# A change to a kernel

A Trainium2 kernel in raw Bass. Each change is traced through the code before it is run; then its result is given, and at the end why.

## The inputs

From the reference program:

~~~python
D_MODEL = 1024
BATCH = 1
SEQ = 512
DEPTH = 2
DEC_BATCH = 8
DEC_SEQ = 1
PAST_LEN = 4096
PAGE_SIZE = 128
MIX_WIDTH = D_MODEL
A_WIDTH = MIX_WIDTH // 2
B_WIDTH = MIX_WIDTH - A_WIDTH
HEAD_DIM = 128
A_HEADS = A_WIDTH // HEAD_DIM
B_HEADS = B_WIDTH // HEAD_DIM
CONV_W = 4
CHUNK = 64
ROPE_BASE = 10000.0
EPS = 1e-6
L2_EPS = 1e-6
FF_RAW = -(-8 * D_MODEL // 3)
D_FF = -(-FF_RAW // 256) * 256
IN_SIZES = (3 * A_WIDTH, A_WIDTH, A_HEADS, A_HEADS, B_WIDTH, B_WIDTH, B_WIDTH, B_WIDTH)
IN_WIDTH = sum(IN_SIZES)
kernel_name = "hybrid_gdn_retention_decoder_step"
_drawn_inputs = setup_inputs
def setup_inputs(seed: int = 0) -> dict:
    key = jax.random.key(seed)
    ks = jax.random.split(key, 20)
    f32 = jnp.float32
    nrm = lambda k, s, sc: jax.random.normal(k, s, f32) * sc
    return {
        "x_prompt": nrm(ks[0], (BATCH, SEQ, D_MODEL), 1.0),
        "x_sample": nrm(ks[1], (DEC_BATCH, DEC_SEQ, D_MODEL), 1.0),
        "state_conv": nrm(ks[2], (DEPTH, DEC_BATCH, CONV_W - 1, 3 * A_WIDTH), 1.0),
        "state_gdn": nrm(ks[3], (DEPTH, DEC_BATCH, A_HEADS, HEAD_DIM, HEAD_DIM), 0.5),
        "state_ret": nrm(ks[4], (DEPTH, DEC_BATCH, B_HEADS, HEAD_DIM, HEAD_DIM), 1.0),
        "w_in": nrm(ks[5], (DEPTH, D_MODEL, IN_WIDTH), D_MODEL ** -0.5),
        "conv_w": nrm(ks[6], (DEPTH, CONV_W, 3 * A_WIDTH), CONV_W ** -0.5),
        "a_log": jnp.log(jax.random.uniform(ks[7], (DEPTH, A_HEADS), f32, 1.0, 16.0)),
        "dt_bias": nrm(ks[8], (DEPTH, A_HEADS), 0.1),
        "gdn_norm_w": 1.0 + nrm(ks[9], (DEPTH, HEAD_DIM), 0.02),
        "ret_norm_w": 1.0 + nrm(ks[10], (DEPTH, HEAD_DIM), 0.02),
        "w_out": nrm(ks[11], (DEPTH, MIX_WIDTH, D_MODEL), MIX_WIDTH ** -0.5),
        "norm_mix_pre": 1.0 + nrm(ks[12], (DEPTH, D_MODEL), 0.02),
        "norm_mix_post": 1.0 + nrm(ks[13], (DEPTH, D_MODEL), 0.02),
        "norm_ffn_pre": 1.0 + nrm(ks[14], (DEPTH, D_MODEL), 0.02),
        "norm_ffn_post": 1.0 + nrm(ks[15], (DEPTH, D_MODEL), 0.02),
        "w_gate_up": nrm(ks[16], (DEPTH, D_MODEL, 2 * D_FF), D_MODEL ** -0.5),
        "w_down": nrm(ks[17], (DEPTH, D_FF, D_MODEL), D_FF ** -0.5),
    }
def setup_inputs(seed=0):
    import zlib
    import numpy as np
    out = dict(_drawn_inputs(seed))
    spreads = {}
    factors = {}
    for name, (base, spread) in spreads.items():
        noise = np.random.default_rng([zlib.crc32(name.encode()), seed]).standard_normal(out[name].shape)
        drawn = base * np.exp(spread * noise) if base else spread * noise
        out[name] = __import__('jax').numpy.asarray(drawn.astype(out[name].dtype))
    for name, factor in factors.items():
        out[name] = (out[name] * factor).astype(out[name].dtype)
    return out
~~~

## The kernel

This version passes the check below. Parts that the changes do not touch are left out, as marked.

~~~python
import math
import concourse.bass as bass
import numpy as np
from concourse import mybir
from contextlib import ExitStack
def trunk(nc, xT, w_slabs, w_ba, w_rows, dt_bias, a_log, conv_hist, state_gdn, state_ret, c_f32, c_rope,
          c_mask, yT, conv_tail, gdn_prompt, ret_prompt, gdn_sample, ret_sample, a_tmp, x_tmp):
    fp32 = mybir.dt.float32
    fp32r = mybir.dt.float32r
    bf16 = mybir.dt.bfloat16
    ALU = mybir.AluOpType
    ACT = mybir.ActivationFunctionType
    P = 128
    KT = 8
    H = 4
    NB = 8
    CW = 4
    QKV = 3 * H
    FT = 22
# ... lines 20 to 22 left out
    NC = 4
    SEQ = NC * P
    HALF = 2 * P
    NBH = NB // 2
    HC = HALF + NBH
# ... lines 28 to 33 stand in the diff
    NG = NC + NB
    NS, NW = 2, 3
# ... lines 36 to 38 left out
    C_ID, C_ONE, C_LE, C_GT = 0, P, 2 * P, 3 * P
    C_GQ = 4 * P
    C_GV = C_GQ + NC * H
    C_GQ2 = C_GV + NC * H
    C_GEND = C_GQ2 + NC * H
# ... lines 44 to 50 stand in the diff
    R_RN = R_GN + 1
    NR = R_RN + 1
    WIN = CW - 1 + SEQ
# ... lines 54 to 57 left out
    with ctx:
        def sb(name, shape, dt=fp32):
            return ctx.enter_context(nc.sbuf_tensor(name, shape, dt))
# ... lines 61 to 63 left out
        cf = sb("cf", [P, NCF])
        mask = sb("mask", [P, LEVELS, P], bf16)
# ... lines 66 to 79 left out
        beta = sb("beta", [P, NG, H])
# ... lines 81 to 85 left out
        c2 = sb("c2", [P, NC, H])
# ... lines 87 to 92 stand in the diff
        tailT = sb("tailT", [P, QKV, TAIL])
        oD = sb("oD", [P, 2 * H, NB])
        sqd = sb("sqd", [P, 2 * H, NB])
# ... lines 96 to 99 left out
        dn = sb("dn", [P, 2 * H, NB])
# ... lines 101 to 109 left out
        G_F = H * 2 * HC
        U = H * P
        HF = 2 * HC
# ... lines 113 to 117 left out
        A0 = UP0 + 4 * HF
        def at(name, where, off, shape, dt=fp32):
            return nc.alloc_sbuf_tensor_at(name, shape, dt, offset=where + 4 * off)
# ... lines 121 to 130 left out
        vT = at("vT", A0, o, [P, H, SEQ])
# ... lines 132 to 135 left out
        qT = at("qT", A0, o, [P, H, SEQ])
        o += H * SEQ
        rT = at("rT", A0, o, [P, QKV, SEQ])
        MT = at("MT", A0, o, [P, NC, H, P])
        wT = at("wT", A0, o, [P, NC, H, P])
        PT = at("PT", A0, o + NC * U, [P, NC, H, P])
        Xinv = at("Xinv", A0, o + 2 * NC * U, [P, NC, H, P])
        Ab = at("Ab", A0, o + 2 * NC * U, [P, NC, H, P])
        kc = at("kc", A0, o + 2 * NC * U, [P, NC, H, P])
        o += QKV * SEQ
        gatesB = at("gatesB", A0, o, [P, H, 2, HC])
        mT0 = at("mT0", A0, o, [P, H, 2, HC])
        o += G_F
# ... lines 149 to 151 left out
        conv = at("conv", A0, o + 2 * (RAW + 1), [P, 2, CONV_N])
        gatesZ = at("gatesZ", A0, o, [P, H, 2, HC])
        assert 4 * HF <= 2 * (RAW + 1 + CONV_N) and G_F <= 2 * (RAW + 1 + CONV_N)
        o += 2 * (RAW + 1 + CONV_N)
        T = at("T", A0, o, [P, 7, H, P])
        oR = at("oR", A0, o + 3 * U, [P, NC, H, P])
        XT = at("XT", A0, o + 3 * U, [P, NC, H, P])
        Xq = at("Xq", A0, o + 2 * U, [P, BL, BL])
# ... lines 160 to 165 stand in the diff
        bv = at("bv", A0, o, [P, NC, H, P])
        o += NC * U
        S = at("S", A0, o, [P, H, P])
# ... lines 169 to 175 left out
        up = at("up", A0, 2 * FT * HF + HF, [P, 2, HC])
# ... lines 177 to 180 left out
        PS = ctx.enter_context(nc.psum_tensor("PS", [P, 8, 512], fp32))
        def bank4(i):
            return PS[:, i, :].rearrange("p (h n) -> p h n", h=H)
        def pj(slot):
            return PS[:, 2 * slot:2 * slot + 2, 0:HC]
        B_BA, B_G, B_ST, B_SD, B_DR, B_DG, B_QK, B_DN = 0, 64, 96, 128, 192, 224, 288, 352
        ident = cf[:, C_ID:C_ID + P]
        ones = cf[:, C_ONE:C_ONE + P]
        m_le = cf[:, C_LE:C_LE + P]
        m_gt = cf[:, C_GT:C_GT + P]
        ba16 = ss[0:4 * H]
        sqh = sqb[:].rearrange("p s (a n) -> p s a n", a=2)
# ... lines 193 to 199 stand in the diff
            return m.unsqueeze(1).to_broadcast([P, H, P])
        def over_cols(v, n=P):
            return v.unsqueeze(2).to_broadcast([P, v.shape[1], n])
        def halves(ap):
            return ap.rearrange("p (a n) -> p a n", a=2)
        def flat2(ap):
            return ap.rearrange("p a b -> p (a b)")
# ... lines 207 to 210 left out
        names = (
# ... lines 212 to 217 left out
            "g_ready conv_done rv_ready rs_ready bv_ready dkin_ready prod_ready mt_ready a_ready xq_ready pt_ready onR_ready "
# ... lines 219 to 228 stand in the diff
            def __init__(self, eng, own):
# ... lines 230 to 233 left out
            def go(self, ins):
                self.n += 1
                ins.then_inc(self.own, 1)
# ... lines 237 to 270 left out
        def _(sp):
# ... lines 272 to 288 left out
            sp.dma_start(mask[:], c_mask).then_inc(s["mask_loaded"], 16)
            sp.dma_start(histT[:], conv_hist).then_inc(s["hist_loaded"], 16)
            for l in range(DEPTH):
                sp.dma_start(adt[:, l, 0, :], dt_bias[l:l + 1, :].to_broadcast([P, H])).then_inc(s["adt_loaded"], 16)
                sp.dma_start(adt[:, l, 1, :], a_log[l:l + 1, :].to_broadcast([P, H])).then_inc(s["adt_loaded"], 16)
            for l in range(DEPTH):
                for n in range(SLABS):
                    if n == 25:
                        sp.wait_ge(s["a_ready"], (l + 1) * NC)
                        for d in range(NBK):
                            r = slice(d * BL, (d + 1) * BL)
                            sp.dma_start(a_tmp[l, :, d].rearrange("c r j -> r c j"), Ab[r, :, :, r].rearrange("p c h j -> p (c h) j")).then_inc(s["a_stored"], 16)
# ... lines 301 to 314 stand in the diff
                    if n == 42:
                        sp.wait_ge(s["silu_done"], (l + 1) * QKV)
                        sp.dma_start(conv_tail[l], tailT[:]).then_inc(s["tail_stored"], 16)
                    if n == 44:
                        sp.wait_ge(s["s_ready"], (l + 1) * NC)
                        sp.dma_start(gdn_prompt[l], S[:]).then_inc(s["state_stored"], 16)
                        sp.wait_ge(s["srf_ready"], l + 1)
                        sp.dma_start(ret_prompt[l], Sr[:]).then_inc(s["state_stored"], 16)
                    if l * SLABS + n >= 2:
                        slab(l * SLABS + n)
            for a, k0, k1 in Y_PARTS:
                sp.wait_ge(s["h_ready"], nth_norm(DEPTH - 1, 3) + a * KT + k1)
# ... lines 327 to 333 left out
        def _(pool):
# ... lines 335 to 339 left out
            def store_state(l, u):
                w = u // 2
                pool.wait_ge(s["dst_new"], l * 16 + u + 1)
                to = (gdn_sample if w < H else ret_sample)[l, w % H, :, 4 * (u % 2):4 * (u % 2) + 4, :]
                pool.dma_start(to, dst[:, u % 2]).then_inc(s[f"dst{u % 2}_stored"], 16)
            for l in range(DEPTH):
                def read_state(u):
                    if u < 2:
                        for a in range(2):
                            pool.wait_ge(s[f"tile_free{a}"], l * TILES // 2 + 4)
                    else:
# ... lines 351 to 390 stand in the diff
                    nc.gpsimd.tensor_tensor(S[:], S[:], over_cols(egc[:, 1, c, :]), ALU.mult).then_inc(s["s_decayed"], 1)
# ... lines 392 to 404 left out
        def _(pe):
            mm, tr = nc.tensor.matmul, nc.tensor.transpose
# ... lines 407 to 436 left out
            for l in range(DEPTH):
# ... lines 438 to 475 left out
                def proj(steps):
                    for _ in range(steps):
                        t, j = divmod(at_step[0], KT)
                        at_step[0] += 1
                        if j == 0:
                            wait_slab(l, t)
                            wait_tile(l, t)
                        ins = mm6(t % 2, (l * SLABS + t) % NW, j, Xh[:, j], Xl[:, j], j == 0, j == KT - 1)
                        if j == KT - 1:
                            ins.then_inc(s["tile_done"], 1)
# ... lines 486 to 520 left out
                def dec_read(u, i):
                    h, b = (u // 2) % H, 4 * (u % 2) + i
                    if i == 0:
                        pe.wait_ge(s[f"dst{u % 2}_loaded"], 16 * (l * 16 + u // 2 + 1))
                        if u == 0:
                            pe.wait_ge(s["eg_ready"], l + 1)
                        if u in (8, 10, 12, 14):
                            pe.wait_ge(s["silu_done"], l * QKV + 2 * H + h + 1)
                            pe.wait_ge(s["kst_ready"], l + 1)
                    if u < 8:
                        ins = mm(PS[:, 7, B_DR + h * NB + b:B_DR + h * NB + b + 1], dst[:, u % 2, i, :], rD[:, h, b:b + 1], start=True, stop=True)
                    else:
                        at_ = B_DG + (h * NB + b) * 2
                        ins = mm(PS[:, 7, at_:at_ + 2], dst[:, u % 2, i, :], qkvD[:, h:2 * H + h + 1:2 * H, b], start=True, stop=True)
                    if i == 3:
                        ins.then_inc(s["dr_mm"], 1)
# ... lines 537 to 547 stand in the diff
                        pe.wait_ge(s["silu_done"], l * QKV + H)
                        pe.wait_ge(s["rs_ready"], (l + 1) * NC)
                        pe.wait_ge(s["oR_ready"], (l + 1) * NC)
# ... lines 551 to 556 left out
                def stats(i, c):
                    if c == 0:
                        pe.wait_ge(s["sqk_ready"], l * 2 * H + i + 1)
                        if i == H:
                            pe.wait_ge(s["kst_ready"], l + 1)
                    at_ = B_ST + c * 2 * H + (i + H) % (2 * H)
                    ins = mm(PS[:, 7, at_:at_ + 1], sqb[:, i % 2, c * P:(c + 1) * P], ones[:, 0:1], start=True, stop=True)
                    if c == NC - 1:
                        ins.then_inc(s["st_mm"], 1)
# ... lines 566 to 588 left out
                def ret_out(c):
# ... lines 590 to 593 left out
                    else:
                        pe.wait_ge(s["catR_done"], l * NC + c - 1)
                    for h in range(H):
# ... lines 597 to 637 stand in the diff
                    cs = slice(c * P, (c + 1) * P)
# ... lines 639 to 695 left out
                proj(KT // 2)
# ... lines 697 to 731 stand in the diff
                    ins.then_inc(s["w_mm"], 1)
# ... lines 733 to 740 stand in the diff
                    if c == 0:
# ... lines 742 to 748 left out
                for c in range(NC):
                    cs = slice(c * P, (c + 1) * P)
                    if c:
                        pe.wait_ge(s["s_ready"], l * NC + c)
                        for h in range(H):
                            ins = mm(PS[:, 4, h * P:(h + 1) * P], wT[:, c, h, :], S[:, h, :], start=False, stop=True, skip_group_check=True)
                        ins.then_inc(s["vn_mm"], 1)
# ... lines 756 to 762 stand in the diff
                    out_tiles(c + 1, c + 2, S_OR, T_OR, H)
# ... lines 764 to 770 stand in the diff
                    if c:
# ... lines 772 to 854 left out
        def _(act):
# ... lines 856 to 867 left out
            for l in range(DEPTH):
                G0, T0 = l * SLABS, l * TILES
                def square(n, k, src, a=None, l=l):
# ... lines 871 to 891 left out
                    to = sqh[:, k % 2] if a is None else sqh[:, k % 2, a]
# ... lines 893 to 950 left out
                def silu_tile(j):
# ... lines 952 to 955 left out
                    to = (kT, vT, qT)[j // H][:, j % H, :]
# ... lines 957 to 959 left out
                    if j < H or j >= 2 * H:
                        i = j if j < H else j - H
                        act.wait_ge(s["silu_done"], l * QKV + j + 1)
                        if i >= 2:
                            act.wait_ge(s["st_mm"], l * 2 * H + i - 1)
                        A(sqb[:, i % 2, 0:SEQ], to, ACT.Square).then_inc(s["sqk_ready"], 1)
                def k_copy(c):
                    act.wait_ge(s["k_T"], l * NC + c + 1)
                    A(ktok[:, c], bank4((4, 5, 6, 4)[c]), ACT.Copy).then_inc(s["kt_ready"], 1)
                def decays(c):
                    act.wait_ge(s["dec_mm"], l * NC + c + 1)
# ... lines 971 to 978 stand in the diff
                            act.wait_ge(s["adt_loaded"], DEPTH * 32)
# ... lines 980 to 982 left out
                        A(gs[:], gs[:], ACT.Ln, bias=1.0).then_inc(s["gate_exp"], 1)
                    if t == 9:
                        act.wait_ge(s["gst_done"], l + 1)
                        A(adec[:], g[:, NC:NG, :], ACT.Exp)
                        A(egc[:].rearrange("p a c h -> p (a c h)"), PS[:, 7, B_G:B_G + 2 * NC * H], ACT.Exp).then_inc(s["eg_ready"], 1)
# ... lines 988 to 1017 left out
                    if t == 19:
                        decays(3)
                        silu_tables()
                        for j in range(H):
                            act.wait_ge(s[f"tile_free{j % 2}"], (T0 + 16 + j) // 2 + 1)
                            A(gatesB[:, j], gatesB[:, j], ACT.Silu).then_inc(s["gB_ready"], 1)
                    if 20 <= t < 28:
                        first_tap(t - 16)
# ... lines 1026 to 1031 stand in the diff
                        A(lrq[:, :, 0:H], sums[:, :, 0:H], ACT.Ln, bias=L2_EPS)
                        step(A(flat2(rqd[:]), PS[:, 7, B_SD:B_SD + 2 * H * NB], ACT.Ln, bias=L2_EPS))
# ... lines 1034 to 1038 left out
                act.wait_ge(s["catR_done"], (l + 1) * NC)
                act.wait_ge(s["catDR_ready"], l + 1)
                for h in range(H):
                    A(Xh[:, H + h], gatesB[:, h], ACT.Copy).then_inc(s["catRh_ready"], 1)
                silu_tables()
# ... lines 1044 to 1051 stand in the diff
                    act.wait_ge(s["o_ready"], l * NC + c + 1)
                    for h in range(H):
# ... lines 1054 to 1059 left out
                def round_cat(c):
                    act.wait_ge(s["cat_done"], l * NC + c + 1)
                    a, cols = heads_of(c)
# ... lines 1063 to 1163 left out
        def _(dve):
# ... lines 1165 to 1173 left out
            for l in range(DEPTH):
# ... lines 1175 to 1242 left out
                def conv_tile(t, between=None):
# ... lines 1244 to 1257 left out
                    dve.wait_ge(s["tap_ready"], l * QKV + j + 1)
                    for w in range(1, CW):
# ... lines 1260 to 1262 left out
                        else:
# ... lines 1264 to 1270 stand in the diff
                        dve.wait_ge(s["dec_mm"], l * NC + c - 1)
                    else:
                        dve.wait_ge(s["rod_mm"], (l + 1) * NC)
                    V.tensor_tensor(din[c], over_heads(m_gt), over_cols(g[:, c, :]), ALU.mult).then_inc(s["dkin_ready"], 1)
                def masked(c):
# ... lines 1276 to 1279 left out
                    V.tensor_tensor(MT[:, c], bank4(6), PT[:, c], ALU.mult).then_inc(s["mt_ready"], 1)
# ... lines 1281 to 1296 stand in the diff
                    dve.wait_ge(s["tO_T"], l * NC + c + 1)
# ... lines 1298 to 1318 stand in the diff
                    if t < 2 * H:
# ... lines 1320 to 1331 left out
                    elif t < 7 * H:
# ... lines 1333 to 1354 stand in the diff
                        for a in range(2):
                            ins = V.tensor_tensor(bad[:, a * NBH:(a + 1) * NBH], ba16[:, a, HALF:HC].unsqueeze(2).to_broadcast([4 * H, NBH, 2 * H]), cf[0:4 * H, C_E8:C_E8 + 2 * H].unsqueeze(1).to_broadcast([4 * H, NBH, 2 * H]), ALU.mult)
# ... lines 1357 to 1373 left out
                    if t == 16:
                        decay_sums(0)
                        decay_sums(1)
                        dve.wait_ge(s["oRsq_ready"], (l + 1) * NC)
                        V.tensor_tensor(nrR[:, 0], nrR[:, 0], cf[:, C_GQ2:C_GQ2 + NC * H], ALU.mult).then_inc(s["nrR_pre"], 1)
                    if t == 17:
# ... lines 1380 to 1383 left out
                        dve.wait_ge(s["kst_ready"], l + 1)
# ... lines 1385 to 1390 stand in the diff
                        masked(1)
# ... lines 1392 to 1394 left out
                    if t == 19:
# ... lines 1396 to 1407 stand in the diff
                        V.tensor_tensor(sqd[:, 0:H], qkvD[:, 2 * H:3 * H], qkvD[:, 2 * H:3 * H], ALU.mult)
                        V.tensor_tensor(sqd[:, H:2 * H], qkvD[:, 0:H], qkvD[:, 0:H], ALU.mult)
                        V.tensor_tensor(dn[:, 0:H], qkvD[:, 2 * H:3 * H], qkvD[:, 0:H], ALU.mult)
                        V.tensor_tensor(dn[:, H:2 * H], rD[:, 0:H], rD[:, H:2 * H], ALU.mult).then_inc(s["prod_ready"], 1)
# ... lines 1412 to 1433 left out
                def decode_cat(gates, hs, row):
                    cols = gates[:].rearrange("p h a n -> p (h a) n")[:, :, HALF:HC]
# ... lines 1436 to 1441 left out
                    V.tensor_tensor(PT[:, c], PT[:, c], bank4(4 + c), ALU.mult).then_inc(s["pt_ready"], 1)
# ... lines 1443 to 1467 left out
                def gate_cat(c):
                    dve.wait_ge(s["oT_T"], l * NC + c + 1)
                    a, cols = heads_of(c)
                    V.scalar_tensor_tensor(gatesZ[:, :, a, cols], bank4(5), prm[:, l, R_GN:R_GN + 1], gatesZ[:, :, a, cols], ALU.mult, ALU.mult).then_inc(s["cat_done"], 1)
                def rest_cat(c):
                    dve.wait_ge(s["cath_ready"], l * NC + c + 1)
                    a, cols = heads_of(c)
# ... lines 1475 to 1558 left out
                def value_block(u):
                    if u >= 2:
                        dve.wait_ge(s["outer_mm"], l * 16 + u - 1)
                    cols = C_E3 + (u // 2 % H) * NB + (u % 2) * 4
                    n = 3 * H * NB
                    V.tensor_tensor(vblks[u % 2], vrows[:, u // 8, :].unsqueeze(1).to_broadcast([n, 4, P]), cf[0:n, cols:cols + 4].unsqueeze(2).to_broadcast([n, 4, P]), ALU.mult).then_inc(s["vblk_ready"], 1)
                def new_state(u):
# ... lines 1566 to 1568 left out
                    to = dst[:, half]
# ... lines 1570 to 1638 left out
def _constants(nc_, heads, seq, nb, past_len=4096, rope_base=10000.0):
    P = 128
    i = np.arange(P)
    gamma = 1.0 - 2.0 ** (-5.0 - np.arange(heads))
    at = np.arange(seq).reshape(nc_, P).T[:, :, None]
    grow = gamma[None, None, :] ** (at + 1.0)
    cols = [np.eye(P), np.ones((P, P)), (i[:, None] <= i[None, :]), (i[:, None] > i[None, :]),
# ... lines 1646 to 1651 stand in the diff
    tok = np.arange(seq, dtype=np.float32)
    new = np.full(nb // 2, past_len, np.float32)
# ... lines 1654 to 1656 left out
    rope = np.stack([np.concatenate([cos, cos]), np.concatenate([-sin, sin])], 1).astype(np.float32)
    rope = np.ascontiguousarray(rope.reshape(P, 2, 2, -1))
# ... lines 1659 to 1665 stand in the diff
    return w.reshape(r // 128, 128, c // 128, 128).transpose(0, 2, 1, 3)
def _slabs(w_in, w_out, w_gate_up, w_down, heads):
    H, out = heads, []
# ... lines 1669 to 1685 left out
def kernel(**inputs):
# ... lines 1687 to 1691 left out
    def add(name, a):
        arrays[name] = np.ascontiguousarray(a)
        args.append(nc.dram_tensor(name, a.shape, mybir.dt.from_np(a.dtype), kind="ExternalInput").ap())
    ins = {n: np.asarray(a) for n, a in inputs.items()}
# ... lines 1696 to 1698 left out
    P, H, kt, half = dim, heads, d // dim, seq // 2
# ... lines 1700 to 1716 left out
    c_f32, rope, mask = _constants(seq // P, H, seq, nb)
# ... lines 1718 to 1740 left out
    return tuple(np.ascontiguousarray(a) for a in (y_prompt, y_sample, conv_prompt, gdn_prompt, ret_prompt, conv_sample, gdn_sample, ret_sample))
~~~

## The check

Each version is built for the chip and then run in the instruction-level simulator with its race detector on. The run must end, and the outputs must be finite and agree with the reference within bounds. A version can fail by a data race, a semaphore race, a deadlock, NaN or inf, wrong values, a read of memory that it has not written, or a refusal by the build. The simulator fills memory that was never written with NaN and refuses most reads of bytes that still belong to an earlier tile.

## Change 1, to the kernel above

~~~diff
--- before.py
+++ after.py
@@ -28,6 +28,7 @@
     LEVELS = 3
     BL = 16
     NBK = P // BL
+    STEPS = 2 * LEVELS
     EPS = 1e-6
     L2_EPS = 1e-6
     SC = float(P) ** -0.5
@@ -44,7 +45,9 @@
     C_GS = C_GEND + H
     C_E3 = C_GS + H
     C_E8 = C_E3 + H * NB
-    NCF = C_E8 + 2 * H
+    C_MS = C_E8 + 2 * H
+    C_MF = C_MS + LEVELS
+    NCF = C_MF + LEVELS
     R_MPRE, R_MPOST, R_FPRE, R_FPOST = 0, KT, 2 * KT, 3 * KT
     R_CONV = 4 * KT
     R_GN = R_CONV + CW * QKV
@@ -87,6 +90,7 @@
         rqs = sb("rqs", [P, NC, H])
         rqs2 = sb("rqs2", [P, NC, H])
         brk = sb("brk", [P, NC, H])
+        brkm = sb("brkm", [P, LEVELS, NC, 2])
         nc1 = sb("nc1", [P, NC, H])
         qkvD = sb("qkvD", [P, QKV, NB])
         rD = sb("rD", [P, QKV, NB])
@@ -160,6 +164,8 @@
         Aq = at("Aq", A0, o + 2 * U + U // 2, [P, BL, BL])
         tq = at("tq", A0, o, [P, BL * BL])
         XqT = at("XqT", A0, o + U, [P, BL, BL])
+        XX_DIST = o + 3 * U - (2 * G_F + H * SEQ + 2 * NC * U)
+        XX = at("XX", A0, o + 3 * U - XX_DIST, [P, XX_DIST + NC * U])
         o += 7 * U
         ktok = at("ktok", A0, o, [P, NC, H, P])
         o += NC * U
@@ -193,7 +199,18 @@
         din = [T[:, 0], T[:, 1], T[:, 0], T[:, 1]]
         Y = [T[:, 2], Yb[:]]
         vnew = [Xinv[:, 1], Xinv[:, 2]]
+        sec = S
+        B_V = (4, 5, 6, 4)
         vblks = [vblk0[:], vblk[:]]
+        def mixed(c, b, low, up, n):
+            pitch = XX_DIST + NC * U
+            return bass.AP(XX, c * U + low, [[pitch, P], [2 * b, n * P // (2 * b)], [XX_DIST + up - low + b, 2], [1, b]])
+        def firsts(c, b, p, n=1):
+            return mixed(c, b, (2 + p) * P, p * P, n)
+        def seconds(c, b, p, n=1):
+            return mixed(c, b, p * P, (2 + p) * P, n)
+        def in_pairs(ap, b):
+            return ap.rearrange("p (j r i) -> p j r i", r=2, i=b)
         def mT(k):
             return mT0[:, k] if k < H else mT1[:, k - H]
         def over_heads(m):
@@ -219,10 +236,10 @@
             "catR_done catDR_ready catD_ready dsq_ready dcat_ready decode_read y_ready x_new s_ready o_ready osum_ready "
             "on_ready cat_done catX_ready catRX_ready m_ready rows_ready vblk_ready dst_new act_a act_ready c1_ready "
             "k3_ready nrR_pre srf_ready gate_up "
-            "hi_split sq_ready xsq_ready rb_ready xh_ready gate_exp eg_ready rk_ready oR_ready oRsq_ready gB_ready silu_done sqk_ready tap_ready kst_ready "
+            "hi_split sq_ready xsq_ready rb_ready xh_ready gate_exp eg_ready rk_ready oR_ready oRsq_ready gB_ready silu_done second_ready sqk_ready tap_ready kst_ready "
             "kt_ready stat_exp dk_ready nrR_ready gZ_ready wT_ready vn_ready osq_ready orms_ready cath_ready "
             "catRh_ready drms_ready dcath_ready gate_silu ah_ready f_ready "
-            "x_zeroed mtk_ready kc_ready kd_ready s_decayed "
+            "cm_ready x_zeroed mtk_ready kc_ready kd_ready s_decayed "
             "dve_step act_step pool_step").split()
         s = {n: sem(n) for n in names}
         class Steps:
@@ -301,14 +318,14 @@
                     if n == 26:
                         sp.wait_ge(s["a_stored"], (l + 1) * NBK * 16)
                         sp.dma_start(Aq[:], a_tmp[l].rearrange("c d r j -> (c d) r j")).then_inc(s["a_loaded"], 16)
-                    if n == 27:
+                    if n == 30:
                         sp.wait_ge(s["xq_ready"], l + 1)
                         for i, x in enumerate((Xq, XqT)):
                             sp.dma_start(x_tmp[l, i].rearrange("c d r j -> (c d) r j"), x[:]).then_inc(s["xq_stored"], 16)
-                    if n == 28:
+                    if n == 31:
                         sp.wait_ge(s["xq_stored"], (l + 1) * 32)
-                        sp.wait_ge(s["x_zeroed"], (l + 1) * 2)
                         for i, x in enumerate((Xinv, XT)):
+                            sp.wait_ge(s["x_zeroed"], l * 2 + i + 1)
                             for d in range(NBK):
                                 r = slice(d * BL, (d + 1) * BL)
                                 sp.dma_start(x[r, :, :, r].rearrange("p c h j -> p (c h) j"), x_tmp[l, i, :, d].rearrange("c r j -> r c j")).then_inc(s["x_loaded"], 16)
@@ -351,40 +368,47 @@
                         pool.wait_ge(s["dr_mm"], l * 16 + u - 1)
                     load_state(l, u, True)
                 def masked_step(i):
-                    n = l * LEVELS * NC + i
+                    n, k, c = l * STEPS + i, i // 2, 2 * (i % 2)
                     if i < 2:
                         pool.wait_ge(s["mask_loaded"], 16)
                         pool.wait_ge(s["xq_stored"], (l + 1) * 32)
                     else:
                         pool.wait_ge(s["y_mm"], n - 1)
-                    mk = mask[:, i // NC:i // NC + 1, :].to_broadcast([P, H, P])
-                    nc.gpsimd.tensor_tensor(T[:, i % 2], MT[:, i % NC], mk, ALU.mult).then_inc(s["mtk_ready"], 1)
+                    mk = mask[:, k:k + 1, :].unsqueeze(1).to_broadcast([P, 2, 2, P])
+                    to = T[:, i % 2].rearrange("p (c a) n -> p c a n", c=2)
+                    nc.gpsimd.tensor_tensor(to, MT[:, c:c + 2, 2:4], mk, ALU.mult).then_inc(s["mtk_ready"], 1)
                 def keys_scaled(c):
-                    if c == 0:
+                    if c == 1:
                         pool.wait_ge(s["c1_ready"], l + 1)
                         pool.wait_ge(s["kt_ready"], (l + 1) * NC)
-                    pool.wait_ge(s["y_mm"], l * LEVELS * NC + 2 * NC + c + 1)
+                    pool.wait_ge(s["y_mm"], l * STEPS + STEPS - 1 + c // 2)
+                    pool.wait_ge(s["second_ready"], l * STEPS + STEPS - 1 + c // 2)
                     nc.gpsimd.tensor_tensor(kc[:, c], ktok[:, c], over_cols(nc1[:, c, :]), ALU.mult).then_inc(s["kc_ready"], 1)
-                    pool.wait_ge(s["kc_ready"], l * NC + c + 1)
+                def keys_decayed(c):
+                    if c:
+                        pool.wait_ge(s["kc_ready"], l * (NC - 1) + c)
                     nc.gpsimd.tensor_tensor(ktok[:, c], ktok[:, c], over_cols(c2[:, c, :]), ALU.mult).then_inc(s["kd_ready"], 1)
                 for u in range(10):
                     read_state(u)
+                for c in range(NC):
+                    pool.wait_ge(s["a_ready"], l * NC + c + 1)
+                    nc.gpsimd.tensor_tensor(MT[:, c, 2:4], MT[:, c, 2:4], Ab[:, c, 0:2], ALU.add).then_inc(s["cm_ready"], 1)
+                pool.wait_ge(s["cm_ready"], (l + 1) * NC)
                 pool.wait_ge(s["a_stored"], (l + 1) * NBK * 16)
                 nc.gpsimd.memset(Xinv[:].rearrange("p c h n -> p (c h n)"), 0.0).then_inc(s["x_zeroed"], 1)
                 pool.wait_ge(s["tO_T"], (l + 1) * NC)
                 nc.gpsimd.memset(XT[:].rearrange("p c h n -> p (c h n)"), 0.0).then_inc(s["x_zeroed"], 1)
-                for i in range(4):
+                masked_step(0)
+                masked_step(1)
+                for i in range(2, 5):
+                    read_state(2 * i + 6)
+                    read_state(2 * i + 7)
                     masked_step(i)
-                for i in range(4, 8):
-                    if i % 2 == 0:
-                        read_state(i + 6)
-                        read_state(i + 7)
-                    masked_step(i)
-                read_state(14)
-                read_state(15)
-                for i in range(8, 12):
-                    masked_step(i)
-                    keys_scaled(i - 8)
+                masked_step(5)
+                for c in range(1, NC):
+                    keys_scaled(c)
+                for c in range(NC):
+                    keys_decayed(c)
                 for c in range(1, NC):
                     pool.wait_ge(s["qs_mm"], l * (NC - 1) + c)
                     pool.wait_ge(s["s_ready"], l * NC + c)
@@ -537,11 +561,13 @@
                 def v_rows(c):
                     if c == 0:
                         pe.wait_ge(s["silu_done"], l * QKV + 2 * H)
-                        pe.wait_ge(s["x_new"], l * LEVELS * NC + (LEVELS - 1) * NC)
-                    else:
-                        pe.wait_ge(s["bv_ready"], l * NC + c)
-                    for h in range(H):
-                        ins = tr(PS[:, 5, h * P:(h + 1) * P], vT[:, h, c * P:(c + 1) * P], ident)
+                        pe.wait_ge(s["a_ready"], (l + 1) * NC)
+                    elif c < 3:
+                        pe.wait_ge(s["catR_done"], l * NC + c + 2)
+                    else:
+                        pe.wait_ge(s["bv_ready"], l * NC + 1)
+                    for h in range(H):
+                        ins = tr(PS[:, B_V[c], h * P:(h + 1) * P], vT[:, h, c * P:(c + 1) * P], ident)
                     ins.then_inc(s["v_T"], 1)
                 def k_rows(c):
                     if c == 0:
@@ -597,41 +623,42 @@
                         ins = tr(PS[:, 5 + c % 2, h * P:(h + 1) * P], oR[:, c, h, :], ident)
                     ins.then_inc(s["tO_T"], 1)
                 def left(i):
-                    m, c = l * LEVELS * NC + i, i % NC
+                    m, b = l * STEPS + i, BL << i // 2
                     pe.wait_ge(s["mtk_ready"], m + 1)
                     if i == 0:
                         pe.wait_ge(s["x_loaded"], (l + 1) * 2 * NBK * 16)
-                        pe.wait_ge(s["catR_done"], (l + 1) * NC)
+                        pe.wait_ge(s["bv_ready"], (l + 1) * NC)
                     else:
                         pe.wait_ge(s["y_ready"], m)
-                    if i >= NC:
-                        pe.wait_ge(s["x_new"], m - NC + 1)
-                    for h in range(H):
-                        ins = mm(PS[:, 4, h * P:(h + 1) * P], T[:, i % 2, h, :], Xinv[:, c, h, :], start=True, stop=True)
+                    if i >= 2:
+                        pe.wait_ge(s["x_new"], m - 1)
+                    for j in range(4):
+                        ins = mm(PS[:, 4, j * P:(j + 1) * P], T[:, i % 2, j, :], firsts(2 * (i % 2) + j // 2, b, j % 2), start=True, stop=True)
                     ins.then_inc(s["y_mm"], 1)
                 def right(i):
-                    m, c = l * LEVELS * NC + i, i % NC
+                    m = l * STEPS + i
                     pe.wait_ge(s["y_ready"], m + 1)
+                    pe.wait_ge(s["second_ready"], m + 1)
                     if i:
                         pe.wait_ge(s["x_new"], m)
-                    if i < (LEVELS - 1) * NC:
-                        for h in range(H):
-                            mm(PS[:, 5, h * P:(h + 1) * P], XT[:, c, h, :], Y[i % 2][:, h, :], start=True, stop=True)
-                    for h in range(H):
-                        ins = mm(PS[:, 6, h * P:(h + 1) * P], Y[i % 2][:, h, :], XT[:, c, h, :], start=True, stop=True)
+                    at_ = 0 if i // 2 < LEVELS - 1 else P // 2
+                    n = P - at_
+                    for c in range(2):
+                        for p in range(2):
+                            mm(PS[:, 5 + c, p * n:(p + 1) * n], sec[:, 2 * c + p, :], Y[i % 2][:, 2 * c + p, at_:P], start=True, stop=True)
+                        for p in range(2):
+                            ins = mm(PS[:, 5 + c, (2 + p) * n:(3 + p) * n], Y[i % 2][:, 2 * c + p, :], sec[:, 2 * c + p, at_:P], start=True, stop=True)
                     ins.then_inc(s["x_mm"], 1)
                 def step_of_inverse(i):
                     if i:
                         right(i - 1)
-                    if i < LEVELS * NC:
+                    if i < STEPS:
                         left(i)
                 def products(c):
                     if c == 0:
-                        pe.wait_ge(s["y_ready"], (l + 1) * LEVELS * NC)
+                        pe.wait_ge(s["y_ready"], (l + 1) * STEPS)
                     if c == 1:
-                        pe.wait_ge(s["bv_ready"], (l + 1) * NC)
-                    if c == 2:
-                        pe.wait_ge(s["x_new"], (l + 1) * LEVELS * NC)
+                        pe.wait_ge(s["x_new"], (l + 1) * STEPS)
                     if c == 3:
                         pe.wait_ge(s["drms_ready"], l + 1)
                         pe.wait_ge(s["decode_read"], l + 1)
@@ -697,35 +724,33 @@
                 blocks_T(2)
                 proj(KT // 2)
                 blocks_T(3)
+                proj(3 * KT + KT // 2)
                 for c in range(NC):
                     proj(KT // 2)
                     ret_out(c)
-                proj(KT)
-                proj(KT)
-                proj(KT // 2)
-                for i in range(10):
+                v_rows(0)
+                for i in range(11):
                     for b in range(KT // 2):
                         proj(1)
-                        if i in (3, 5, 7, 9):
-                            stats(H + (i - 3) // 2, b)
-                            dec_read(5 + i, b)
-                            dec_read(6 + i, b)
-                    step_of_inverse(i)
-                v_rows(0)
-                pe.wait_ge(s["prod_ready"], l + 1)
-                mm(PS[:, 7, B_SD:B_SD + 2 * H * NB], ones, flat2(sqd[:]), start=True, stop=True)
-                mm(PS[:, 7, B_QK:B_QK + 2 * H * NB], ones, flat2(dn[:]), start=True, stop=True).then_inc(s["sd_mm"], 1)
-                for i in range(10, 13):
-                    proj(KT // 2)
-                    step_of_inverse(i)
-                    v_rows(i - 9)
+                        if i in (1, 3, 5, 7):
+                            stats(H + i // 2, b)
+                            dec_read(7 + i, b)
+                            dec_read(8 + i, b)
+                    if i < 3:
+                        v_rows(i + 1)
+                    elif i < 10:
+                        step_of_inverse(i - 3)
+                    if i == 7:
+                        pe.wait_ge(s["prod_ready"], l + 1)
+                        mm(PS[:, 7, B_SD:B_SD + 2 * H * NB], ones, flat2(sqd[:]), start=True, stop=True)
+                        mm(PS[:, 7, B_QK:B_QK + 2 * H * NB], ones, flat2(dn[:]), start=True, stop=True).then_inc(s["sd_mm"], 1)
                 assert at_step[0] == 32 * KT
                 pe.wait_ge(s["dsq_ready"], l + 1)
                 mm(PS[:, 7, B_DN:B_DN + 2 * H * NB], ones, flat2(dn[:]), start=True, stop=True).then_inc(s["dsum_mm"], 1)
                 for c in range(NC):
                     products(c)
-                for c in range(NC):
-                    pe.wait_ge(s["kc_ready"], l * NC + c + 1)
+                for c in range(1, NC):
+                    pe.wait_ge(s["kc_ready"], l * (NC - 1) + c)
                     pe.wait_ge(s["pt_ready"], l * NC + c + 1)
                     for h in range(H):
                         ins = mm(PS[:, 4 + c, h * P:(h + 1) * P], kc[:, c, h, :], XT[:, c, h, :], start=True, stop=True)
@@ -733,8 +758,10 @@
                 pe.wait_ge(s["catRX_ready"], l + 1)
                 out_tiles(0, 1, S_OR, T_OR, H)
                 def u_rows(c):
-                    pe.wait_ge(s["wT_ready"], l * NC + (1 if c == 0 else NC))
-                    if c:
+                    if c == 0:
+                        pe.wait_ge(s["pt_ready"], l * NC + 1)
+                    else:
+                        pe.wait_ge(s["wT_ready"], (l + 1) * (NC - 1))
                         pe.wait_ge(s["vn_ready"], l * NC + c)
                     for h in range(H):
                         ins = mm(PS[:, 4, h * P:(h + 1) * P], XT[:, c, h, :], bv[:, c, h, :], start=h == 0, stop=c == 0, skip_group_check=True)
@@ -756,7 +783,7 @@
                         if c >= 2:
                             pe.wait_ge(s["cat_done"], l * NC + c - 1)
                         else:
-                            pe.wait_ge(s["wT_ready"], (l + 1) * NC)
+                            pe.wait_ge(s["wT_ready"], (l + 1) * (NC - 1))
                         for h in range(H):
                             ins = mm(PS[:, 5, h * P:(h + 1) * P], qT[:, h, cs], S[:, h, :], start=True, stop=True)
                         ins.then_inc(s["qs_mm"], 1)
@@ -764,7 +791,7 @@
                     pe.wait_ge(s["vn_ready"], l * NC + c + 1)
                     pe.wait_ge(s["kd_ready"], l * NC + c + 1)
                     if c == 0:
-                        pe.wait_ge(s["wT_ready"], (l + 1) * NC)
+                        pe.wait_ge(s["wT_ready"], (l + 1) * (NC - 1))
                     for h in range(H):
                         ins = mm(PS[:, 7, h * P:(h + 1) * P], ktok[:, c, h, :], vnew[c % 2][:, h, :], start=True, stop=True)
                     ins.then_inc(s["ds_mm"], 1)
@@ -971,8 +998,24 @@
                     for h in range(H):
                         ins = A(PT[:, c, h, :], PS[:, 5, h * P:(h + 1) * P], ACT.Exp, bias=lrq[:, c, H + h:H + h + 1])
                     ins.then_inc(s["dk_ready"], 1)
+                def second_blocks(i):
+                    m, b = l * STEPS + i, BL << i // 2
+                    if i == 0:
+                        act.wait_ge(s["state_stored"], l * 32)
+                        act.wait_ge(s["x_loaded"], (l + 1) * 2 * NBK * 16)
+                    else:
+                        act.wait_ge(s["x_mm"], m)
+                    if i >= 2:
+                        act.wait_ge(s["x_new"], m - 1)
+                    for c in range(2):
+                        to = in_pairs(flat2(sec[:, 2 * c:2 * c + 2, :]), b)
+                        ins = A(to, seconds(2 * (i % 2) + c, b, 0, 2), ACT.Copy)
+                    ins.then_inc(s["second_ready"], 1)
                 for t in range(32):
                     hi(G0 + t + NW)
+                    if t >= 27:
+                        for i in ((0,), (1, 2), (3,), (5,), ())[t - 27]:
+                            second_blocks(i)
                     if t == 6:
                         act.wait_ge(s["gate_pre"], l + 1)
                         if l == 0:
@@ -1026,6 +1069,7 @@
                     if 21 <= t < 29:
                         silu_tile(t - 17)
                     if t == 29:
+                        second_blocks(4)
                         exp_tables()
                         act.wait_ge(s["sd_mm"], l + 1)
                         sums = PS[:, 7, B_ST:B_ST + NC * 2 * H].rearrange("p (c t) -> p c t", c=NC)
@@ -1044,8 +1088,8 @@
                 for a in range(2):
                     act.wait_ge(s[f"tile_free{a}"], (T0 + 32) // 2)
                 A(gatesZ[:], gatesZ[:], ACT.Silu).then_inc(s["gZ_ready"], 1)
-                for c in range(NC):
-                    act.wait_ge(s["w_mm"], l * NC + c + 1)
+                for c in range(1, NC):
+                    act.wait_ge(s["w_mm"], l * (NC - 1) + c)
                     A(wT[:, c], bank4(4 + c), ACT.Copy).then_inc(s["wT_ready"], 1)
                 exp_tables()
                 def row_squares(c):
@@ -1264,7 +1308,7 @@
                             ins.then_inc(s["conv_done"], 1)
                 def v_scaled(c):
                     dve.wait_ge(s["v_T"], l * NC + c + 1)
-                    V.tensor_tensor(bv[:, c], bank4(5), over_cols(beta[:, c, :]), ALU.mult).then_inc(s["bv_ready"], 1)
+                    V.tensor_tensor(bv[:, c], bank4(B_V[c]), over_cols(beta[:, c, :]), ALU.mult).then_inc(s["bv_ready"], 1)
                 def decay_sums(c):
                     dve.wait_ge(s["g_ready"], l + 1)
                     if c >= 2:
@@ -1281,16 +1325,18 @@
                 def blocks_scaled(c):
                     dve.wait_ge(s["aT_T"], l * NC + c + 1)
                     V.tensor_tensor(Ab[:, c], bank4(4), over_cols(brk[:, c, :]), ALU.mult).then_inc(s["a_ready"], 1)
-                def solve():
-                    step(V.memset(Xq[:], 0.0))
-                    step(V.memset(Xq[:].rearrange("p r j -> p (r j)")[:, 0:BL * BL:BL + 1], 1.0))
-                    dve.wait_ge(s["a_loaded"], (l + 1) * 16)
-                    for j in range(BL - 1):
+                def solve(j0, j1):
+                    if j0 == 0:
+                        step(V.memset(Xq[:], 0.0))
+                        step(V.memset(Xq[:].rearrange("p r j -> p (r j)")[:, 0:BL * BL:BL + 1], 1.0))
+                        dve.wait_ge(s["a_loaded"], (l + 1) * 16)
+                    for j in range(j0, j1):
                         below, n = slice(j + 1, BL), BL - 1 - j
                         part = tq[:, 0:n * (j + 1)].rearrange("p (r i) -> p r i", r=n)
                         step(V.tensor_tensor(part, Aq[:, below, j:j + 1].to_broadcast([P, n, j + 1]), Xq[:, j:j + 1, 0:j + 1].to_broadcast([P, n, j + 1]), ALU.mult))
                         step(V.tensor_tensor(Xq[:, below, 0:j + 1], Xq[:, below, 0:j + 1], part, ALU.subtract))
-                    V.tensor_copy(XqT[:], Xq[:].rearrange("p r j -> p j r")).then_inc(s["xq_ready"], 1)
+                    if j1 == BL - 1:
+                        V.tensor_copy(XqT[:], Xq[:].rearrange("p r j -> p j r")).then_inc(s["xq_ready"], 1)
                 def gate_ret(c):
                     if c == 0:
                         dve.wait_ge(s["gB_ready"], (l + 1) * H)
@@ -1298,21 +1344,28 @@
                     a, cols = heads_of(c)
                     V.scalar_tensor_tensor(gatesB[:, :, a, cols], bank4(5 + c % 2), prm[:, l, R_RN:R_RN + 1], gatesB[:, :, a, cols], ALU.mult, ALU.mult).then_inc(s["catR_done"], 1)
                 def inverse(i):
-                    m = l * LEVELS * NC
-                    if i < LEVELS * NC:
-                        c = i % NC
+                    m = l * STEPS
+                    if i < STEPS:
+                        c0 = 2 * (i % 2)
                         dve.wait_ge(s["y_mm"], m + i + 1)
-                        V.tensor_tensor(Y[i % 2], bank4(4), over_cols(brk[:, c, :]), ALU.mult).then_inc(s["y_ready"], 1)
+                        V.tensor_tensor(Y[i % 2], bank4(4), over_cols(flat2(brkm[:, i // 2, c0:c0 + 2, :])), ALU.mult).then_inc(s["y_ready"], 1)
                     if i:
-                        c = (i - 1) % NC
+                        c0, b = 2 * ((i - 1) % 2), BL << (i - 1) // 2
                         dve.wait_ge(s["x_mm"], m + i)
-                        if i - 1 >= NC:
-                            dve.wait_ge(s["x_new"], m + i - NC)
+                        if i > 2:
+                            dve.wait_ge(s["x_new"], m + i - 2)
                         else:
                             dve.wait_ge(s["x_loaded"], (l + 1) * 2 * NBK * 16)
-                        if i - 1 < (LEVELS - 1) * NC:
-                            V.tensor_tensor(Xinv[:, c], Xinv[:, c], bank4(5), ALU.subtract)
-                        V.tensor_tensor(XT[:, c], XT[:, c], bank4(6), ALU.subtract).then_inc(s["x_new"], 1)
+                        for c in (c0, c0 + 1):
+                            ps = PS[:, 5 + c - c0]
+                            if 2 * b < P:
+                                dve.wait_ge(s["second_ready"], m + i)
+                                low, up = firsts(c, b, 0, 2), seconds(c, b, 0, 2)
+                                V.tensor_tensor(low, low, in_pairs(ps[:, 0:2 * P], b), ALU.subtract)
+                                ins = V.tensor_tensor(up, up, in_pairs(ps[:, 2 * P:4 * P], b), ALU.subtract)
+                            else:
+                                ins = V.tensor_tensor(XT[:, c, :, b:P], XT[:, c, :, b:P], ps[:, 0:4 * b].rearrange("p (h n) -> p h n", h=H), ALU.subtract)
+                        ins.then_inc(s["x_new"], 1)
                 def ret_normed(c):
                     V.tensor_tensor(oR[:, c], oR[:, c], over_cols(nrR[:, 1, c * H:(c + 1) * H]), ALU.mult).then_inc(s["onR_ready"], 1)
                 for t in range(32):
@@ -1333,22 +1386,20 @@
                         def between():
                             if t == 20:
                                 blocks_scaled(3)
-                            if t in (21, 22):
-                                gate_ret(2 * (t - 21))
-                                gate_ret(2 * (t - 21) + 1)
-                            if t >= 25:
-                                inverse(2 * (t - 25))
+                            for c in {24: (0,), 25: (1,), 26: (3,)}.get(t, ()):
+                                gate_ret(c)
+                            for c in {26: (0,), 27: (2, 3)}.get(t, ()):
+                                v_scaled(c)
                         conv_tile(t, between)
                     else:
                         done(t)
                         if t == 7 * H:
                             dve.wait_ge(s["silu_done"], (l + 1) * QKV)
                         freed(V.tensor_tensor(gatesZ[:, t - 7 * H], pj(t % 2), rb[:], ALU.mult), t)
-                        inverse(2 * (t - 25))
-                        if t >= 30:
-                            v_scaled(2 * (t - 30) + 1)
                     if not (3 * H <= t < 4 * H or 5 * H <= t < 7 * H):
                         lo(G0 + t + NW)
+                    if 28 <= t < 31:
+                        inverse(2 * (t - 28) + 1)
                     if t == 1:
                         dve.wait_ge(s["ba_done"], l + 1)
                         step(V.tensor_tensor(ba16[:], PS[0:4 * H, 6:8, 0:HC], rb[0:4 * H], ALU.mult))
@@ -1385,6 +1436,8 @@
                         dve.wait_ge(s["eg_ready"], l + 1)
                         step(V.tensor_tensor(brk[:], beta[:, 0:NC, :], rq[:, :, H:2 * H], ALU.mult))
                         V.scalar_tensor_tensor(nc1[:], brk[:], -1.0, egc[:, 0], ALU.mult, ALU.mult).then_inc(s["c1_ready"], 1)
+                        for k in range(LEVELS):
+                            step.go(V.scalar_tensor_tensor(brkm[:, k], brk[:, :, 2:4], cf[:, C_MS + k:C_MS + k + 1], cf[:, C_MF + k:C_MF + k + 1].unsqueeze(2).to_broadcast([P, NC, 2]), ALU.mult, ALU.add))
                         masked(0)
                         decay_sums(2)
                     if t == 18:
@@ -1396,12 +1449,14 @@
                         blocks_scaled(1)
                         masked(3)
                         blocks_scaled(2)
-                    if t == 21:
-                        solve()
-                    if 25 <= t < 31:
-                        inverse(2 * (t - 24) - 1)
-                        if t >= 29:
-                            v_scaled(2 * (t - 29))
+                    if 21 <= t < 24:
+                        solve(5 * (t - 21), 5 * (t - 20))
+                    if t == 25:
+                        gate_ret(2)
+                    if t == 26:
+                        v_scaled(1)
+                    if 27 <= t < 31:
+                        inverse(2 * (t - 27))
                     if t == 28:
                         dve.wait_ge(s["silu_done"], (l + 1) * QKV)
                         step.need()
@@ -1646,6 +1701,8 @@
             grow.reshape(P, -1), (P ** -0.5 / grow).reshape(P, -1), (grow ** 2).reshape(P, -1),
             np.broadcast_to(gamma[None, :] ** seq, (P, heads)), np.broadcast_to(gamma[None, :], (P, heads)),
             np.tile(np.eye(heads * nb), (4, 1))[:P], np.tile(np.eye(2 * heads), (P, 1))[:P]]
+    second = np.stack([(i >> k) & 1 for k in range(4, 7)], 1)
+    cols += [second, 1 - second]
     c_f32 = np.concatenate([np.asarray(c, np.float64) for c in cols], 1).astype(np.float32)
     half = P // 2
     inv = np.float32(rope_base) ** (-np.arange(half, dtype=np.float32) / np.float32(half))
@@ -1659,7 +1716,7 @@
     mask = np.zeros((P, 3, P))
     for k in range(4, 7):
         j, r = i[:, None], i[None, :]
-        mask[:, k - 4, :] = (j >> (k + 1) == r >> (k + 1)) & ((r >> k) & 1 == 1) & ((j >> k) & 1 == 0)
+        mask[:, k - 4, :] = (j >> (k + 1) == r >> (k + 1)) & ((r >> k) & 1 != (j >> k) & 1)
     return c_f32, rope, mask
 def _blocks(w):
     r, c = w.shape
~~~

### Trace

1. Hunks in the diff's order.
- Constants: STEPS = 2·LEVELS = 6; cf gains the 3+3 columns C_MS and C_MF.
- brkm [P,3,4,2] is added. XX spans from Xinv to XT.
- sec aliases S; B_V = (4,5,6,4); mixed, firsts and seconds build access patterns over XX.
- Semaphores second_ready and cm_ready are added.
- SP: the Xq store moves from n=27 to n=30, the Xinv/XT loads from n=28 to n=31, and x_zeroed is awaited per buffer.
- Pool: masked_step covers two chunks; keys_scaled runs for c=1..3; keys_decayed is separate; Ab is added into MT heads 2 and 3.
- PE: v_rows moves to banks 4/5/6/4; left and right are rewritten on banks 4 and 5/6; the schedule is re-cut; kc_ready, wT_ready and w_mm drop to 3 per layer.
- ACT: second_blocks fills sec, called at t=27..30.
- DVE: solve is split, inverse is rewritten, and gate_ret, v_scaled and inverse move to other t.
- Host: the second columns and a symmetric mask.

2. XX geometry. XX starts at o+3U−XX_DIST and XT at o+3U. The base is therefore 2·G_F+H·SEQ+2·NC·U, which has to be Xinv's offset. Lines 121-130 and 132-135 are left out, so rT's own offset cannot be read; the start is consistent if vT and another buffer each take G_F. `firsts` addresses even blocks of Xinv head 2+p and odd blocks of XT head p. Dim 0 steps exactly one XX row and the later steps stay inside that row, so the Trainium skill's SBUF rule, that partitions come from dim 0 alone, is kept.

3. Does the merged algebra hold? T carries head 2+p above the diagonal (MT) and head p below it (the added Ab, already scaled by brk).
- left, even columns: T.T @ firsts gives A21·X11 of head 2+p on odd rows.
- left, odd columns: it gives (X22·A21)ᵀ of head p on even rows.
- brkm scales odd rows by brk and even rows by 1, matching `[second, 1 - second]`.
- right: sec.T @ Y yields the updates for firsts, and Y.T @ sec those for seconds.
- At b=64 only columns 64..127 are kept, n=64, heads in order 0,1,2,3, as `XT[:, c, :, b:P]` expects.

The values are right.

4. Projection count on PE. Old after blocks_T(3): 16+20+40+12 = 88. New: 28+16+44 = 88. The assertion of 32·KT holds. Those 88 steps start at tile 21. So ret_out(0..3) fall at tile positions 25.0, 25.5, 26.0 and 26.5, v_rows(0) at 26.5, v_rows(1..3) at 27.0, 27.5 and 28.0, and step_of_inverse(0..6) at 28.5, 29.0 up to 31.5.

5. Early handshakes. gate_ret(0) is in DVE's t=24, (1) in t=25, (2) at the end of t=25, (3) in t=26. ret_out(2) at 26.0 needs catR_done of l·4+1, given by gate_ret(0). v_rows(0) needs silu_done of l·12+8, reached by silu_tile(7) at ACT t=24. solve ends at DVE t=23, before SP's n=30. SP's n=31 needs tO_T of 4 through x_zeroed, reached at 26.5. second_blocks(0) at ACT t=27 waits only for state_stored and x_loaded, so it can pass. These close.

6. Per-layer counts: y_mm 6, x_mm 6, y_ready 6, x_new 6, second_ready 6. DVE runs inverse(0) at the end of t=27, then (1),(2) in t=28, (3),(4) in t=29 and (5),(6) in t=30. The totals agree with the waits; what remains is the order inside t=28.

7. Layer 0, ACT at t=28, in code order:
- hi(31).
- `for i in ((0,), (1, 2), (3,), (5,), ())[t - 27]` picks (1, 2), so second_blocks(1) and then second_blocks(2).
- Further down, `if 21 <= t < 29: silu_tile(t - 17)`, which is silu_tile(11), the last of QKV = 12.

second_blocks(1) waits for x_mm ≥ 1. That is right(0), issued at 29.0, which needs y_ready 1 (inverse(0), DVE t=27) and second_ready 1 (ACT t=27). It passes. second_blocks(2) waits for x_mm ≥ 2, and by `if i >= 2` for x_new ≥ 1.

8. Who gives x_mm = 2? right(1) does, with `pe.wait_ge(s["y_ready"], m + 1)` = 2, second_ready 2 and x_new 1. y_ready 2 and x_new 1 both come only from DVE's inverse(1): its first half writes Y[1], and its second half ends in the x_new increment.

9. DVE at t=28, in code order. 28 is not below 7·H, so the else branch runs:
- done(28).
- `if t == 7 * H: dve.wait_ge(s["silu_done"], (l + 1) * QKV)`, which waits for 12.
- the gatesZ write, then lo(31).
- only after those, `if 28 <= t < 31: inverse(2 * (t - 28) + 1)`, which is inverse(1).

Can silu_done reach 12 earlier? `silu_tile(t - 17)` over t=21..28 covers j=4..11. The other waits, such as l·QKV+2H+h+1 in dec_read, count one per tile. So the twelfth belongs to silu_tile(11). Line 959, with the increment itself, is left out, but SP's n=42 wait uses the same total of 12 per layer.

10. The circle closes. DVE waits for silu_done 12. ACT's silu_tile(11) stands behind second_blocks(2). second_blocks(2) waits for x_mm 2 and x_new 1. right(1) waits for y_ready 2. inverse(1) stands behind DVE's silu_done wait.

Could another instruction break it? DVE and ACT run their own streams in order, and the skill states that their queues are strict FIFO. No other call of inverse or second_blocks ahead of the blocked ones adds the missing counts to these semaphores. In the earlier code no ACT wait at t=28 named one of the inverse's own semaphores, so this circle did not arise.

11. Other places, briefly. dec_read indices 8..15 and stats 4..7 match the old ones. stats(7) at i=7 needs silu_tile(11)'s square, which is stuck in the same circle. brkm's operands are legal [P,1] scalars and broadcasts, and its cf columns come from the host. sec is written by second_blocks before right reads it, under the second_ready wait.

12. Weighing: the algebra, counts and early ordering close, and no earlier fault shows in the printed lines. The DVE/ACT/PE circle at t=28 of layer 0 depends on no timing, so it should be met on every schedule. The forecast is a deadlock, with outputs never reached.

Verdict before the run: it deadlocks (chance of passing: 4 in 100).

### Result

The version read memory that it had not written, or went out of bounds.

~~~text
RuntimeError: Attempt to read data for sbuf tensor XX_83 (id: 87) accessed memory that's potentially conflicting with
  - Xinv_66 (line 124, 
~~~

## Trying a fix

`XX_83` is the tensor read and `Xinv_66` the conflicting one; line 124 is the return in `at`, where both are placed, and the rest is cut. `Xinv` and `XT` are written by `memset` and the `x_loaded` DMAs under their own names. The change's `mixed` then reads those bytes through `XX`, which wrote none; `second_blocks(0)` and `left(0)` do this first. Every such access must name the tensor that owns the bytes. So each becomes two: even blocks from `Xinv`, odd ones from `XT`. Views of one wide `XX` would also span live tiles. Step 10's circle lies behind: `second_blocks(2)` blocks `silu_tile(11)`, which DVE awaits before `inverse(1)`. It moves to ACT's t=29.

~~~diff
--- before.py
+++ after.py
@@ -165,6 +165,4 @@
         tq = at("tq", A0, o, [P, BL * BL])
         XqT = at("XqT", A0, o + U, [P, BL, BL])
-        XX_DIST = o + 3 * U - (2 * G_F + H * SEQ + 2 * NC * U)
-        XX = at("XX", A0, o + 3 * U - XX_DIST, [P, XX_DIST + NC * U])
         o += 7 * U
         ktok = at("ktok", A0, o, [P, NC, H, P])
@@ -204,10 +202,9 @@
         vblks = [vblk0[:], vblk[:]]
         def mixed(c, b, low, up, n):
-            pitch = XX_DIST + NC * U
-            return bass.AP(XX, c * U + low, [[pitch, P], [2 * b, n * P // (2 * b)], [XX_DIST + up - low + b, 2], [1, b]])
+            return [in_pairs(flat2(x[:, c, h:h + n, :]), b)[:, :, r, :] for r, (x, h) in enumerate(((Xinv, low), (XT, up)))]
         def firsts(c, b, p, n=1):
-            return mixed(c, b, (2 + p) * P, p * P, n)
+            return mixed(c, b, 2 + p, p, n)
         def seconds(c, b, p, n=1):
-            return mixed(c, b, p * P, (2 + p) * P, n)
+            return mixed(c, b, p, 2 + p, n)
         def in_pairs(ap, b):
             return ap.rearrange("p (j r i) -> p j r i", r=2, i=b)
@@ -634,5 +631,7 @@
                         pe.wait_ge(s["x_new"], m - 1)
                     for j in range(4):
-                        ins = mm(PS[:, 4, j * P:(j + 1) * P], T[:, i % 2, j, :], firsts(2 * (i % 2) + j // 2, b, j % 2), start=True, stop=True)
+                        to = in_pairs(PS[:, 4, j * P:(j + 1) * P], b)
+                        for r, x in enumerate(firsts(2 * (i % 2) + j // 2, b, j % 2)):
+                            ins = mm(to[:, :, r, :], T[:, i % 2, j, :], x, start=True, stop=True)
                     ins.then_inc(s["y_mm"], 1)
                 def right(i):
@@ -1010,10 +1009,11 @@
                     for c in range(2):
                         to = in_pairs(flat2(sec[:, 2 * c:2 * c + 2, :]), b)
-                        ins = A(to, seconds(2 * (i % 2) + c, b, 0, 2), ACT.Copy)
+                        for r, x in enumerate(seconds(2 * (i % 2) + c, b, 0, 2)):
+                            ins = A(to[:, :, r, :], x, ACT.Copy)
                     ins.then_inc(s["second_ready"], 1)
                 for t in range(32):
                     hi(G0 + t + NW)
                     if t >= 27:
-                        for i in ((0,), (1, 2), (3,), (5,), ())[t - 27]:
+                        for i in ((0,), (1,), (2, 3), (5,), ())[t - 27]:
                             second_blocks(i)
                     if t == 6:
@@ -1361,7 +1361,8 @@
                             if 2 * b < P:
                                 dve.wait_ge(s["second_ready"], m + i)
-                                low, up = firsts(c, b, 0, 2), seconds(c, b, 0, 2)
-                                V.tensor_tensor(low, low, in_pairs(ps[:, 0:2 * P], b), ALU.subtract)
-                                ins = V.tensor_tensor(up, up, in_pairs(ps[:, 2 * P:4 * P], b), ALU.subtract)
+                                for k, parts in enumerate((firsts(c, b, 0, 2), seconds(c, b, 0, 2))):
+                                    got = in_pairs(ps[:, 2 * k * P:2 * (k + 1) * P], b)
+                                    for r, x in enumerate(parts):
+                                        ins = V.tensor_tensor(x, x, got[:, :, r, :], ALU.subtract)
                             else:
                                 ins = V.tensor_tensor(XT[:, c, :, b:P], XT[:, c, :, b:P], ps[:, 0:4 * b].rearrange("p (h n) -> p h n", h=H), ALU.subtract)
~~~

No access goes through `XX` any more, and each half keeps its columns, so values and semaphore counts stay: the increment sits on the last instruction of each group. `silu_tile(11)` now waits only for `second_blocks(1)`, which needs `right(0)` and thus only `inverse(0)`; `second_blocks(2)` still precedes `right(2)`. Risks are strided PSUM outputs of `left`, left-out waits around t=28 and t=29, and a race or wrong order elsewhere that the early stop hid. Chance of passing: 66 in 100.

The patched version passed the check.

The pass confirms that accesses under the writers' names and the moved `second_blocks(2)` suffice together; neither hunk was tested alone, nor on a chip. The circle is cured; the other hunks change names and split accesses, not addresses, so for the aliasing they only quiet the check, provided `XX` starts at `Xinv`'s offset, which rests on left-out lines. `left` now issues eight matmuls. A wide span is no fault: `T` already covers `XT`. `silu_tile(11)` also waits for `st_mm`, and `right(0)` for `second_ready`. Moving the `second_blocks` loop below `silu_tile` would also break the circle.

## Why change 1 failed

The check refuses most "reads of bytes that still belong to an earlier tile", and goes by tensor name, not address alone. Before the change, `left` and `right` read under the writers' names, and no printed ACT wait named one of the inverse's own semaphores ahead of the twelfth `silu_done`. In-order queues make a wait hold all behind it. If the offsets match, by the code only the checker objects to the aliasing; the circle would also stop a chip.

The trace in hindsight. Step 2 went wrong. It checked where `XX` starts and how it steps, and took matching addresses as enough. It never asked under which tensor name those bytes were written. Step 11 looked at who writes `sec` before it is read, but not at who writes `XX`, and step 5 let `second_blocks(0)` pass on its waits. Step 12's "no earlier fault" was therefore false, since both candidate reads come before the circle: `second_blocks(0)` is in ACT's t=27, and `inverse(0)` in DVE's t=27 waits for `left(0)`. Its forecast of a deadlock was accordingly not what ended the run.

The circle of steps 7 to 10 survives a recount, but no run showed it, because the check stopped earlier.

To carry over. When a change adds a tensor at a fixed offset over existing buffers so that one access pattern spans both, check that the last writers of the bytes it reads use the new tensor or views of it, or else split the access under the writers' names, and do so before tracing later waits. Then trace those waits all the same, since the first fault can hide a circle behind it.
